# A change to a kernel

A Trainium2 kernel in raw Bass. Each change is traced through the code before it is run; then its result is given, and at the end why.

## The inputs

From the reference program:

~~~python
D_MODEL = 1024
BATCH = 1
SEQ = 256
DEPTH = 1
EPS = 1e-6
D_FF = 2816
MLA_HEADS = 8
MLA_Q_RANK = 384
MLA_KV_RANK = 256
MLA_NOPE = 64
MLA_ROPE = 32
MLA_V = 64
MLA_THETA = 10000.0
MLA_WIDTH = MLA_HEADS * MLA_V
DIL_HEADS = 8
DIL_HEAD_DIM = 64
DIL_PATTERNS = ((128, 1), (512, 4), (2048, 16))
DIL_WIDTH = DIL_HEADS * DIL_HEAD_DIM
ROPE_THETA = 500000.0
ROPE_DIM = DIL_HEAD_DIM // 4
N_BRANCH = 2
Q_BLOCK = 128
NEG = -1e30
IN_SPLITS = (MLA_Q_RANK, MLA_KV_RANK, MLA_ROPE, DIL_WIDTH, DIL_WIDTH, DIL_WIDTH, N_BRANCH * D_MODEL)
IN_DIM = int(sum(IN_SPLITS))
GRID_W = 64
CTX_LEN = 256
CONV_W = 3
M_HEADS = 4
M_HEAD_DIM = 128
M_WIDTH = M_HEADS * M_HEAD_DIM
M_CHUNK = 64
A_HEADS = 4
A_SUB_DIM = 64
A_V_DIM = 2 * A_SUB_DIM
A_WIDTH = A_HEADS * A_V_DIM
ROPE_BASE = 10000.0
ROPE_FREQS = A_SUB_DIM // 4
S_HEADS = 8
S_HEAD_DIM = 64
S_WIDTH = S_HEADS * S_HEAD_DIM
S_GROUPS = 2
S_STATE = 128
S_CHUNK = 64
S_CONV_DIM = S_WIDTH + 2 * S_GROUPS * S_STATE
N_BRANCH_2 = 3
def setup_inputs(seed=0):
    out = dict(first_inputs(seed))
    for name, value in second_inputs(seed + 1).items():
        if name != "x":
            out[name + "_2"] = value
    return out
def setup_inputs(seed=0):
    import zlib
    import numpy as np
    out = dict(_drawn_inputs(seed))
    spreads = {}
    factors = {'ffn2_post_g': 3.69,
     'b_mod_2': 3.35,
     'norm1_g_2': 6.407,
     'norm2_g_2': 5.452,
     'm_conv_w_2': 3.408,
     'm_conv_b_2': 200.0,
     'm_igate_b_2': 200.0,
     'm_fgate_b_2': 2.906,
     'm_norm_g_2': 21.651,
     'a_qnorm_g_2': 8.0,
     'a_knorm_g_2': 8.0,
     'a_lambda_2': 8.0,
     'a_subln_g_2': 22.159,
     's_conv_b_2': 25.104,
     's_d_2': 200.0,
     's_norm_g_2': 8.0}
    for name, (base, spread) in spreads.items():
        noise = np.random.default_rng([zlib.crc32(name.encode()), seed]).standard_normal(out[name].shape)
        drawn = base * np.exp(spread * noise) if base else spread * noise
        out[name] = __import__('jax').numpy.asarray(drawn.astype(out[name].dtype))
    for name, factor in factors.items():
        out[name] = (out[name] * factor).astype(out[name].dtype)
    return out
~~~

## The kernel

This version passes the check below. Parts that the changes do not touch are left out, as marked.

~~~python
from contextlib import ExitStack
import numpy as np
import concourse.bass as bass
from concourse import mybir
F32 = mybir.dt.float32
F32R = mybir.dt.float32r
I32 = mybir.dt.int32
ALU = mybir.AluOpType
ACT = mybir.ActivationFunctionType
AX_X = mybir.AxisListType.X
P = 128
T = 256
TT = 2 * T
D = 1024
DC = D // P
FF = 2816
FC = FF // P
TILE = 1024
RING = 6
# ... lines 20 to 23 left out
SCALE_MLA = float(NOPE + ROPE_D) ** -0.5
# ... lines 25 to 72 left out
ORDER = weight_order()
NT = len(ORDER)
AT = {(m, n): t for t, (m, _, n) in enumerate(ORDER)}
def columns(names):
    at, n = {}, 0
    for name, width in names:
        at[name] = n
        n += width
    return at, n
VEC, NVEC = columns([
# ... lines 83 to 93 left out
def table_constants():
# ... lines 95 to 118 left out
    place = np.stack([t // grid_w, t % grid_w]).astype(np.float32)
# ... lines 120 to 153 left out
    at, n = {}, start
    for name, width in names:
        at[name] = (n, width)
        n += width
    return at, n
MEM, END_COMMON = regions([
# ... lines 160 to 163 left out
ARENA_1, END_1 = regions([
# ... lines 165 to 167 left out
ARENA_2, END_2 = regions([
    ("mq", 1024), ("mk", 2048), ("mv", 2048), ("mo", 1024), ("mst", 1536), ("ym", 1024),
    ("sx", 2048), ("sB", 1024), ("sC", 512), ("sz", 1024), ("ys", 1024), ("xdt", 4096), ("sg", 3072),
    ("t0", 512), ("tc", 1024), ("rowm", 512), ("rowl", 256)], END_COMMON)
ATT, _ = regions([("aq", 1024), ("ak", 2048), ("av", 2048), ("mo", 1024), ("ya", 1024)], ARENA_2["mq"][0])
ROWS, END_ROWS = regions([
    ("raw", 512), ("z", 512), ("sp", 512), ("da", 512), ("b", 512), ("m", 512), ("r0", 512),
    ("colr", 2048)], ARENA_2["xdt"][0])
# ... lines 176 to 181 stand in the diff
SQUARES = {"q_norm": 3, "kv_norm": 2}
SQ_BASE = {name: sum(SQUARES.get(m, 4) for m in NORMS[:i]) for i, name in enumerate(NORMS)}
SCALED = ["ffn1_pre", "mix_pre", "ffn2_pre", "norm2"]
POSTS = ["ffn1_post", "mix_post", "ffn2_post"]
FFNS = ["1", "2", "3"]
BANKED = ([f"cq{n}" for n in range(3)] + [f"ckv{n}" for n in range(2)] + ["kr"]
# ... lines 188 to 208 left out
def tile_of(name):
    for m in ("g1_", "g2_"):
        if name.startswith(m):
            return AT[(m[:2], int(name[3:]))]
    if name == "uk3":
        return AT[("uk", 0)]
    if name.startswith("m1_"):
        return AT[("wb", int(name[3:]) // 2)]
    if name.startswith("m2_"):
        return AT[("ws", int(name[3]) // 2)]
    if name == "rows":
        return AT[("rows", 0)]
    return AT[(name.rstrip("0123456789"), int(name[len(name.rstrip("0123456789")):]))]
def two_blocks(nc, dram):
    with ExitStack() as ctx:
# ... lines 224 to 227 left out
        psum = ctx.enter_context(nc.psum_tensor("psum", [P, 8, 512], F32))
        sems = {}
        def S(name):
            if name not in sems:
                sems[name] = ctx.enter_context(nc.semaphore(name))
            return sems[name]
        def place(at, width):
            if at < SPLIT_AT:
                return low[:, at:at + width]
            return high[:, at - SPLIT_AT:at - SPLIT_AT + width]
# ... lines 238 to 243 left out
        ring = view(MEM, "ring", RING)
        h = view(MEM, "h", DC)
        u1 = place(MEM["u"][0], DC * T).rearrange("p (a b) -> p a b", a=DC)
        u2 = view(MEM, "u", DC)
        vec = view(MEM, "vec")
        cst = view(MEM, "cst")
        gates = view(MEM, "gates", 24)
# ... lines 251 to 256 stand in the diff
        root = view(MEM, "root")
        inv = view(MEM, "inv")
        ones = view(MEM, "ones")
        small = view(MEM, "small")
        modc = view(MEM, "modc", 48)
        sq = place(MEM["scratch"][0], 2048).rearrange("p (a b) -> p a b", a=DC)
# ... lines 263 to 268 left out
        gmod = small[:, 80:104]
# ... lines 270 to 284 left out
        def v(name, i=0, a=0, b=P):
            return vec[a:b, VEC[name] + i:VEC[name] + i + 1]
# ... lines 287 to 293 left out
        cq, ckv, kr = A1("cq", 3), A1("ckv", 2), A1("kr")
        wuq, wkr = A1("wuq", 3), A1("wkr", 8)
        q, kh, qd, kd = A1("q", 8), A1("kh", 8), A1("qd", 4), A1("kd", 4)
        va, vd = A1("va", 2), A1("vd", 2)
        prob, probt = A1("p", 2, 2), A1("pt", 2, 2)
# ... lines 299 to 304 stand in the diff
        xdt = A2("xdt").rearrange("p (d s f) -> p d s f", d=2, s=4)
        sg = A2("sg").rearrange("p (g s t) -> p g s t", g=2, s=6)
        t0, tc = A2("t0", 4), A2("tc").rearrange("p (j s r) -> p j s r", j=4, s=4)
        rowm, rowl = A2("rowm", 2), A2("rowl")
        conv_dst = {"mk": mk, "mq": mq, "sx": sx, "sb": sB, "sc": sC}
# ... lines 310 to 326 left out
        def bank_free(eng, name):
            i = BANK_AT[name]
            if i >= 2:
                eng.wait_ge(S(f"bank{i % 2}_read"), i // 2)
        def product_ready(eng, name):
            if name in SMALL_AT:
                eng.wait_ge(S("small_products"), SMALL_AT[name] + 1)
            else:
                eng.wait_ge(S("tiles_used"), tile_of(name) + 1)
# ... lines 336 to 339 left out
        def bank(name):
            return psum[:, PJ[BANK_AT[name] % 2], :]
# ... lines 342 to 345 left out
        def _(sp_):
            sp_.dma_start(h, dram["x"]).then_inc(S("x_loaded"), 16)
            for s in range(RING):
                sp_.dma_start(ring[:, s, :], dram["stream"][s]).then_inc(S(f"slot{s}_loaded"), 16)
            with sp_.Fori(1, NT // RING) as i:
                for s in range(RING):
                    sp_.wait_ge(S("tiles_used"), (i - 1) * RING + s + 1)
                    sp_.dma_start(ring[:, s, :], dram["stream"][bass.ds(i * RING + s, 1)].rearrange("a p n -> (a p) n"))\
                       .then_inc(S(f"slot{s}_loaded"), 16)
            for t in range(NT // RING * RING, NT):
                sp_.wait_ge(S("tiles_used"), t - RING + 1)
                sp_.dma_start(ring[:, t % RING, :], dram["stream"][t]).then_inc(S(f"slot{t % RING}_loaded"), 16)
# ... lines 358 to 362 left out
        def _(pe):
            def tile_wait(t, more=0):
                pe.wait_ge(S(f"slot{t % RING}_loaded"), more * 16 + 16 * (t // RING + 1))
                return ring[:, t % RING, :]
            def cols(t, out, rhs, more=0, chunk_ready=lambda k: None):
                w = tile_wait(t, more)
                for k in range(DC):
# ... lines 370 to 375 stand in the diff
            def split_product(out, w, cols_, x, start, stop, **kw):
                (w_hi, w_lo), (x_hi, x_lo) = w, x
# ... lines 378 to 383 stand in the diff
                    pe.wait_ge(S("roots"), i)
                for k in range(n):
                    step = k if name in SQUARES else k // 2
# ... lines 387 to 394 stand in the diff
                    if hid is not None:
                        pe.wait_ge(S("hidden_ready"), hid)
                    for a in range(2):
# ... lines 398 to 404 left out
                        mm.then_inc(S("tiles_used"), 1)
                def down(par, t, hid, first, last, more=0):
# ... lines 407 to 412 left out
                    mm.then_inc(S("tiles_used"), 1)
                for par in range(2):
                    gate_up(par, 2 * par)
                if k == 1:
                    pe.wait_ge(S("residual"), 16)
# ... lines 418 to 442 left out
            def wide(name, toks, lhs, banks):
                for kk in range(4):
                    w = tile_wait(AT[(name, kk)])
                    for n in range(toks):
                        for j in range(2):
                            mm = pe.matmul(psum[:, banks[n], :], lhs(2 * kk + j, n), w[:, j * 512:(j + 1) * 512],
                                           start=kk + j == 0, stop=kk + j == 4)
                    mm.then_inc(S("tiles_used"), 1)
# ... lines 451 to 453 left out
            sums_wide("ffn1_post")
            pe.wait_ge(S("tables_loaded"), 64)
            modulation(0, 18, 0)
            sums_wide("mix_pre")
            u1k = lambda k: u1[:, k, :]
# ... lines 459 to 468 stand in the diff
                mm = pe.matmul(bank("kr")[64:96, 0:T], wkr[:, k, :], u1[:, k, :], start=k == 0, stop=k == DC - 1)
# ... lines 470 to 481 stand in the diff
                pe.matmul(bank(name), c("rot_dil", P), x[:, 2 * (n % 2):2 * (n % 2) + 2, :],
                          start=True, stop=True).then_inc(S("small_products"), 1)
            w = tile_wait(AT[("uk", 0)])
            pe.wait_ge(S("kv_scaled"), 2)
            for n in range(4):
# ... lines 487 to 493 left out
                mm.then_inc(S("tiles_used" if n == 3 else "small_products"), 1)
            w = tile_wait(AT[("uv", 0)])
# ... lines 496 to 499 left out
            mm.then_inc(S("tiles_used"), 1)
# ... lines 501 to 567 left out
            for n in range(8):
                name = f"m1_{n}"
                bank_free(pe, name)
                for s, (m, o, last) in enumerate([("wa", oa, n % 2), ("wb", ob, n % 2)]):
                    w = tile_wait(AT[(m, n // 2)])
# ... lines 573 to 578 left out
                    if last:
                        mm.then_inc(S("tiles_used"), 1)
# ... lines 581 to 583 left out
            for n in range(8):
                pe.wait_ge(S("merged"), 8)
                cols(AT[("out1", n)], acc[n], lambda k: merged1[:, k, :])
            sums_wide("mix_post")
            modulation(18, 36, 1)
            sums_wide("ffn2_pre")
            ffn(1)
# ... lines 591 to 618 stand in the diff
                mm = pe.transpose(psum[:, 0, s * P:(s + 1) * P], r0[:, s * P:(s + 1) * P], ident)
            mm.then_inc(S("cols_turned"), 1)
            pe.wait_ge(S("cols_in"), 2)
            for j in range(4):
                for s in range(4):
                    i = 4 * j + s
                    mm = pe.transpose(psum[:, 1 + i // 8, i % 8 * 64:i % 8 * 64 + 64],
# ... lines 626 to 632 stand in the diff
                    pe.wait_ge(S("cols_copied"), 3)
                else:
                    pe.wait_ge(S("m_scores_copied"), hd)
                for s in range(4):
                    mm = pe.matmul(psum[:, 2 + s // 2, s % 2 * T:(s % 2 + 1) * T], mk[:, hd, s * P:(s + 1) * P],
# ... lines 638 to 662 left out
            for i in range(8):
                if i < 7:
# ... lines 665 to 670 stand in the diff
            pe.wait_ge(S("conv_done"), 16)
            for g in range(2):
# ... lines 673 to 812 left out
            for n in range(8):
                for s, (m, o) in enumerate([("wm", ym), ("wat", ya), ("ws", ys)]):
# ... lines 815 to 819 left out
                    w = tile_wait(AT[(m, n // 2)])
# ... lines 821 to 824 left out
                    if s == 0 and n % 2:
                        mm.then_inc(S("tiles_used"), 1)
                    if s == 1:
                        mm.then_inc(S("small_products"), 1)
                    if s == 2:
                        if n % 2:
                            mm.then_inc(S("tiles_used"), 2)
# ... lines 832 to 840 left out
        def _(act):
            steps = [0]
            def link(ins):
# ... lines 844 to 853 stand in the diff
                if i:
                    act.wait_ge(S("inverses"), i)
                act.activation(root, half_bank(SUMS, 0), ACT.Sqrt, scale=1.0 / features, bias=eps)\
                   .then_inc(S("roots"), 1)
            def input_uppers(k, name, count, before=lambda n: None):
                for n in range(DC):
                    before(n)
                    act.wait_ge(S(name), count + n + 1)
                    act.activation(u_hi[:, n, :], u1[:, n, :], ACT.Copy).then_inc(S("input_upper"), 1)
# ... lines 863 to 865 left out
            def upper(k, j, more=0):
                t = AT[(f"gate{FFNS[k]}", 0)] + j
                act.wait_ge(S(f"slot{t % RING}_loaded"), more * 16 + 16 * (t // RING + 1))
                if k or j >= RING or not isinstance(more, int):
                    act.wait_ge(S("tiles_used"), more * RING + (t - RING + 1))
# ... lines 871 to 893 left out
            def ffn(k):
                base = FC * k
                def gate(par, f, reuse, more=None):
                    used = AT[(f"up{FFNS[k]}", f)] + 1 if more is None else \
                        more * RING + (AT[(f"up{FFNS[k]}", 2 + par)] + 1)
                    act.wait_ge(S("tiles_used"), used)
# ... lines 900 to 903 left out
            def ffn_conv():
                base = 2 * FC
                def gate(par, f, reuse, more=None):
                    used = AT[("up3", f)] + 1 if more is None else more * RING + (AT[("up3", 2 + par)] + 1)
                    act.wait_ge(S("tiles_used"), used)
                    act.wait_ge(S("hidden_ready"), f + (base - 1))
                    for s, dst in enumerate((cg, ca)):
                        act.activation(dst[:, par, :], half_bank(PJ[par], s), ACT.Identity,
                                       scale=vec[:, bass.ds(f + (VEC["fconv"] + FC * (2 + s)), 1)])\
                           .then_inc(S("conv_centers"), 1)
# ... lines 914 to 919 stand in the diff
            act.dma_start(vec, dram["vec"]).then_inc(S("tables_loaded"), 16)
            act.dma_start(cst, dram["cst"]).then_inc(S("tables_loaded"), 16)
# ... lines 922 to 937 left out
            def post_squares(name, last_tile, scale=1.0):
                squares(name, lambda k: psum[:, k, :], lambda k: act.wait_ge(S("tiles_used"), last_tile + 1), scale)
                take_root(name, D)
            post_squares("ffn1_post", AT[("down1", FC - 1)])
            squares("mix_pre", lambda k: h[:, 2 * k:2 * k + 2, :], lambda k: act.wait_ge(S("residual"), 2 * k + 2))
            act.activation(row_exp, v("row_alog"), ACT.Exp).then_inc(S("early"), 1)
            act.wait_ge(S("lam_sums"), 1)
            act.activation(lam[:, 2:4], lam[:, 0:2], ACT.Exp).then_inc(S("early"), 1)
# ... lines 946 to 966 stand in the diff
                act.activation(vd[:, n, :], psum[:, n, :], ACT.Copy).then_inc(S("vd_copied"), 1)
            for n in range(4):
                copy_bank(f"uk{n}", kh[0:64, 2 * n:2 * n + 2, :], bank(f"uk{n}")[0:64, :])
            act.wait_ge(S("tiles_used"), AT[("uv", 0)] + 1)
            for n in range(2):
                act.activation(va[:, n, :], psum[:, 2 + n, :], ACT.Copy).then_inc(S("va_copied"), 1)
            for n in range(4):
                copy_bank(f"uq{n}", q[0:96, 2 * n:2 * n + 2, :], bank(f"uq{n}")[0:96, :])
            def exps(k):
# ... lines 976 to 979 left out
                for j in range(2):
                    src = sbias[:, k % 2, j, :] if k < 8 else psum[:, k % 2, j * T:(j + 1) * T]
                    act.activation(prob[:, k % 2, j, :], src, ACT.Exp, bias=negmax[:, x + j:x + j + 1],
                                   scale=1.0 if k < 8 else SCALE_MLA, accum_out=den[:, x + j:x + j + 1])\
                       .then_inc(S("exps"), 1)
            def turned(k):
# ... lines 986 to 988 left out
                act.activation(probt[:, k % 2, :, :], psum[:, 2 + k % 2, :], ACT.Copy).then_inc(S("turned_copied"), 1)
# ... lines 990 to 996 left out
            squares("ffn2_pre", lambda k: h[:, 2 * k:2 * k + 2, :], lambda k: act.wait_ge(S("residual"), 8 + 2 * k + 2))
# ... lines 998 to 1005 left out
            squares("ctx", lambda k: ctx_raw[:, 2 * k:2 * k + 2, :], lambda k: act.wait_ge(S("sums"), 8))
            take_root("ctx", D)
            def shift_half(s):
                for n in range(DC):
# ... lines 1010 to 1019 stand in the diff
                wide_ = m in ("mk", "sx") or m == "sb"
                product_ready(act, name)
                table = "mconv" if m in ("mk", "mq") else "sconv"
                dst = conv_dst[m][:, n, :]
                src = bank(name) if wide_ else bank(name)[:, 0:T]
                act.activation(dst, src, ACT.Identity, scale=v(table, 8 + wt)).then_inc(S("conv_center2"), 1)
# ... lines 1026 to 1042 stand in the diff
            act.wait_ge(S("cols_turned"), 2)
            for n in range(2):
                act.activation(tc[:, 2 * n:2 * n + 2], psum[:, 1 + n, :], ACT.Copy).then_inc(S("cols_copied"), 1)
            for n in range(4):
                copy_bank(f"sz{n}", sz[:, n, :], None, ACT.Silu)
            def m_scores(hd):
# ... lines 1049 to 1051 left out
                act.activation(mst[:, 0:4, :], psum[:, 2:4, :], ACT.Copy, scale=SCALE_M).then_inc(S("m_scores_part"), 1)
                act.activation(mst[:, 4:6, :], psum[:, 2, :], ACT.Copy, scale=SCALE_M).then_inc(S("m_scores_copied"), 1)
            def m_exps(i):
# ... lines 1055 to 1060 left out
                act.activation(hidden[:, i % 2, :], psum[:, i % 2, T:TT], ACT.Exp).then_inc(S("m_floor"), 1)
            m_scores(0)
            m_exps(0)
            for i in range(8):
# ... lines 1065 to 1070 left out
                act.activation(silu[:, i % 2, :], psum[:, 6 + i % 2, T:TT], ACT.Abs).then_inc(S("m_abs"), 1)
            for g in range(2):
                act.wait_ge(S("sg_ready"), g + 1)
                act.activation(sg[:, g, 0:4, :], psum[:, 2:4, :], ACT.Copy).then_inc(S("sg_part"), 1)
                act.activation(sg[:, g, 4:6, :], psum[:, 2, :], ACT.Copy).then_inc(S("sg_copied"), 1)
# ... lines 1076 to 1087 left out
            act.activation(sq[:, 0:4, :], ym, ACT.Square).then_inc(S("branch_squares"), 1)
            copy_bank("aq0", aq[:, 0, :])
            act.wait_ge(S("ys_done"), 1)
            act.activation(tmp[:, 0:4, :], ys, ACT.Square).then_inc(S("branch_squares"), 1)
            copy_bank("aq1", aq[:, 1, :])
            act.wait_ge(S("branch_sums"), 1)
            act.activation(tmp[:, 4:8, :], psum[:, 2:4, :], ACT.Sqrt, scale=1.0 / 128, bias=eps).then_inc(S("branch_roots"), 1)
            copy_bank("aq2", aq[:, 2, :])
            act.wait_ge(S("branch_sums"), 2)
            act.activation(hidden, psum[:, 6, :], ACT.Sqrt, scale=1.0 / 256, bias=eps).then_inc(S("branch_roots"), 1)
# ... lines 1098 to 1104 left out
            act.wait_ge(S("tiles_used"), AT[("av", 3)] + 1)
# ... lines 1106 to 1154 left out
        def _(dve):
# ... lines 1156 to 1233 left out
            def ffn_conv():
                base = 2 * FC
                def side(dst, s, par, f, tap):
                    a, b = (slice(1, T), slice(0, T - 1)) if tap == 0 else (slice(0, T - 1), slice(1, T))
                    w = vec[:, bass.ds(f + (VEC["fconv"] + FC * (2 * tap + s)), 1)]
                    dve.scalar_tensor_tensor(out=dst[:, par, a], in0=half_bank(PJ[par], s)[:, b], scalar=w,
                                             in1=dst[:, par, a], op0=ALU.mult, op1=ALU.add).then_inc(S("conv_sides"), 1)
# ... lines 1241 to 1253 left out
            def mod_copy(n0, n1):
                dve.wait_ge(S("tiles_used"), AT[("mod", n1 - 1)] + 1)
# ... lines 1256 to 1272 left out
            dve.tensor_reduce(lam[:, 0:2], lp[:, :, 0, :], AX_X, ALU.add).then_inc(S("lam_sums"), 1)
# ... lines 1274 to 1283 left out
            link(dve.tensor_scalar(turns[:, :, 1, :], turns[:, :, 1, :], 0.25, None, ALU.add))
            link(dve.tensor_scalar(turns, turns, MAGIC, None, ALU.add))
            link(dve.tensor_scalar(turns, turns, -MAGIC, None, ALU.add))
            for part in two_pi_parts():
                link(dve.scalar_tensor_tensor(out=ang, in0=turns, scalar=-part, in1=ang, op0=ALU.mult, op1=ALU.add))
# ... lines 1289 to 1296 stand in the diff
                       lambda n: v("kv_norm", n), "kv_scaled")
            def rotate(x, rows, name, sin, cos, t, heads, done):
                product_ready(dve, name)
                width = heads * T
                rot = bank(name)[rows, 0:width].rearrange("p (a b) -> p a b", a=heads)
# ... lines 1302 to 1306 left out
                dve.tensor_tensor(x, x, tt, ALU.add).then_inc(S(done), 1)
# ... lines 1308 to 1343 left out
            def out(k):
                r = slice(64 * (k % 2), 64 * (k % 2) + 64)
                dve.wait_ge(S("outs"), k + 1)
                dst = ob[r, k // 2, :] if k < 8 else oa[r, (k - 8) // 2, :]
                dve.tensor_copy(dst, psum[r, 6 + k % 2, 0:T]).then_inc(S("outs_copied"), 1)
# ... lines 1349 to 1356 left out
            for n in range(8):
# ... lines 1358 to 1361 left out
                dve.scalar_tensor_tensor(out=rt[:, T:TT], in0=gates[:, 8 + n, :], scalar=1.0, in1=bank(name)[:, T:TT],
                                         op0=ALU.add, op1=ALU.mult).then_inc(read_done(name), 1)
                evacuated(dve, name)
                dve.tensor_tensor(merged1[:, n, :], rt[:, 0:T], rt[:, T:TT], ALU.add).then_inc(S("merged"), 1)
# ... lines 1366 to 1371 left out
            def modulated_gain(n, m, who, g):
                link(dve.scalar_tensor_tensor(out=gmod[:, 8 * n:8 * n + 8], in0=modc[:, m:m + 8, who], scalar=1.0,
                                              in1=vec[:, VEC[g]:VEC[g] + 8], op0=ALU.add, op1=ALU.mult))
# ... lines 1375 to 1387 stand in the diff
                for s in range(2):
                    o = T * (1 - s if swap else s)
                    ins = dve.tensor_copy(raw[a:a + 32, o:o + T], rows[a:a + 32, s * T:(s + 1) * T])
                    if a == 96 and s == 1:
                        ins.then_inc(read_done("rows"), 1)
# ... lines 1393 to 1395 left out
            dve.tensor_scalar(z, raw, c("sign", 1), row_bias, ALU.mult, ALU.add).then_inc(S("rows_z"), 1)
            def conv(i):
# ... lines 1398 to 1401 left out
                dst = conv_dst[m][:, n, :]
                src = bank(name) if wide_ else bank(name)[:, 0:T]
                if wide_:
                    dst, src = (a.rearrange("p (s t) -> p s t", s=2) for a in (dst, src))
                lo, hi = ((slice(None), slice(None), slice(0, T - 1)), (slice(None), slice(None), slice(1, T))) if wide_ \
# ... lines 1407 to 1410 left out
                dve.scalar_tensor_tensor(out=dst[lo], in0=src[hi], scalar=v(table, 16 + wt), in1=dst[lo], op0=ALU.mult,
                                         op1=ALU.add).then_inc(read_done(name), 1)
# ... lines 1413 to 1422 left out
            dve.scalar_tensor_tensor(out=r0[0:64, :], in0=bank("ish")[0:64, :], scalar=v("row_ibias", 0, 0, 64),
                                     in1=bsum[0:64, :], op0=ALU.add, op1=ALU.subtract).then_inc(read_done("ish"), 1)
# ... lines 1425 to 1435 left out
            dve.wait_ge(S("colr_zero"), 1)
            for j in range(4):
# ... lines 1438 to 1442 left out
                link(dve.tensor_tensor_scan(colr[96:P, j, b + 1:TT], one(TT - b - 1, 96), da[96:P, b:TT - 1],
                                            0.0, ALU.mult, ALU.add))
                ins = dve.tensor_scalar(colr[96:P, j, b - CHUNK:b], rowl[96:P, j * CHUNK:b], -1.0, None, ALU.mult)
                if j < 3:
                    link(ins)
                else:
# ... lines 1449 to 1454 stand in the diff
                if i == 0:
                    dve.wait_ge(S("cols_copied"), 1)
# ... lines 1457 to 1459 left out
                dve.tensor_tensor(arg[:, i % 2], psum[:, i % 2, 0:T].unsqueeze(1).broadcast_to([P, 4, T]),
                                  t0[:, :, row:row + 1].broadcast_to([P, 4, T]), ALU.add).then_inc(S("m_args"), 1)
# ... lines 1462 to 1466 left out
            def m_out(i):
# ... lines 1468 to 1471 left out
                dst = inv if d else ym[:, hd, :]
                dve.tensor_tensor(dst, psum[:, 6 + d, 0:T], silu[:, d, :], ALU.mult).then_inc(S("m_out"), 1)
# ... lines 1474 to 1491 left out
            def s_args(hd):
                dve.wait_ge(S("s_rows"), hd + 1)
                dve.wait_ge(S("cols_copied"), 3)
                for d in range(2):
# ... lines 1496 to 1499 left out
                    dve.tensor_tensor(arg[:, d].rearrange("p s (j t) -> p s j t", j=4),
                                      row.unsqueeze(1).broadcast_to([P, 4, 4, CHUNK]),
                                      col.broadcast_to([P, 4, 4, CHUNK]), ALU.add).then_inc(S("s_args"), 1)
# ... lines 1503 to 1567 left out
            def a_combine(i):
# ... lines 1569 to 1573 left out
                dve.scalar_tensor_tensor(out=prob2[:, i % 2, 0, :], in0=prob2[:, i % 2, 1, :], scalar=rden[:, x + 1:x + 2],
                                         in1=prob2[:, i % 2, 0, :], op0=ALU.mult, op1=ALU.add).then_inc(S("a_probs"), 1)
# ... lines 1576 to 1595 left out
            for n in range(8):
                for s in range(3):
# ... lines 1598 to 1600 left out
                    dst = hidden[:, s, :] if s < 2 else silu[:, 0, :]
# ... lines 1602 to 1609 left out
                dve.tensor_tensor(merged2[:, n, :], hidden[:, 0, :], silu[:, 0, :], ALU.add).then_inc(S("merged"), 1)
# ... lines 1611 to 1613 left out
            dve.wait_ge(S("tiles_used"), AT[("out2", 7)] + 1)
            for n in range(DC):
                dve.scalar_tensor_tensor(out=h[:, n, :], in0=acc[n], scalar=mhalf[:, n:n + 1], in1=h[:, n, :],
                                         op0=ALU.mult, op1=ALU.add).then_inc(S("added"), 1)
            dve.wait_ge(S("added"), 8)
            begin_feed_forward(2, "norm2", (), range(4, RING), lambda n: gmod[:, 16 + n:17 + n], "prescaled")
            ffn_conv()
            dve.wait_ge(S("tiles_used"), AT[("down3", FC - 1)] + 1)
            for n in range(DC):
                dve.scalar_tensor_tensor(out=h[:, n, :], in0=acc[n], scalar=modc[:, 40 + n, 0:1], in1=h[:, n, :],
# ... lines 1624 to 1632 stand in the diff
                sgn = 1 - 2 * d
# ... lines 1634 to 1639 stand in the diff
                for d in range(2):
                    causal("s", 2 * hd + d, d, d)
# ... lines 1642 to 1650 left out
def _stream(x):
# ... lines 1652 to 1654 left out
    rows = np.zeros((D, P), np.float32)
# ... lines 1656 to 1734 left out
~~~

## The check

Each version is built for the chip and then run in the instruction-level simulator with its race detector on. The run must end, and the outputs must be finite and agree with the reference within bounds. A version can fail by a data race, a semaphore race, a deadlock, NaN or inf, wrong values, a read of memory that it has not written, or a refusal by the build. The simulator fills memory that was never written with NaN and refuses most reads of bytes that still belong to an earlier tile. The race detector takes semaphore waits and drains, with what follows from them, as order. Queue order serves between TensorE's matmuls and transposes, except in the row-tile case below; on another engine it does not order a compute instruction's write after an earlier compute instruction's read, whatever the distance. It also counts as data races, when nothing orders them, two engines on one PSUM bank and 32-partition quadrant, reads included; two matmuls from different row tiles of one tiling mode into one bank and quadrant; and two Pool instructions in which different Q7 cores both read or both write the same 16 partitions, the cores being counted from each operand's start partition. A wait on an engine's compute instruction covers its earlier compute instructions. Most reads of SBUF or PSUM bytes last written under another tensor's name are refused, padding included.

## Change 1, to the kernel above

~~~diff
--- before.py
+++ after.py
@@ -176,6 +176,10 @@
 PARTS, END_PARTS = regions([("ring_hi", RING * TILE), ("ring_lo", RING * TILE), ("u_hi", DC * T), ("u_lo", DC * T),
                             ("hidden_hi", 2 * T), ("hidden_lo", 2 * T)], 0)
 assert SPLIT_AT + END_PARTS <= min(ARENA_1["tab"][0], ARENA_2["sz"][0])
+assert END_1 + DC * T <= END_2
+SPLIT_TILES = list(range(AT[("cq", 0)], AT[("dv", 3)] + 1)) + list(range(AT[("rows", 0)], AT[("sz", 3)] + 1))
+SPLIT_1 = AT[("dv", 3)] + 1 - AT[("cq", 0)]
+SPLIT_INDEX = {t: i for i, t in enumerate(SPLIT_TILES)}
 NORMS = ["ffn1_pre", "ffn1_post", "mix_pre", "q_norm", "kv_norm", "mix_post", "ffn2_pre", "ffn2_post",
          "ctx", "norm1", "norm2"]
 NORM_AT = {name: i for i, name in enumerate(NORMS)}
@@ -251,6 +255,15 @@
         ctx_raw = place(ARENA_2["sz"][0], DC * T).rearrange("p (a b) -> p a b", a=DC)
         hidden = view(MEM, "hidden", 2)
         silu = view(MEM, "silu", 2)
+        own_parts = nc.alloc_sbuf_tensor_at("own_parts", [P, RING * TILE], F32R, offset=start + 4 * MEM["ring"][0])
+        u_parts = nc.alloc_sbuf_tensor_at("u_parts", [P, DC * TT], F32R, offset=start + 4 * MEM["u"][0])
+        scratch_parts = nc.alloc_sbuf_tensor_at("scratch_parts", [P, DC * TT], F32R, offset=start + 4 * MEM["scratch"][0])
+        late_parts = nc.alloc_sbuf_tensor_at("late_parts", [P, DC * T], F32R, offset=start + 4 * END_1)
+        tile_lo = own_parts[:, :].rearrange("p (a b) -> p a b", a=RING)
+        p1_hi = u_parts[:, DC * T:2 * DC * T].rearrange("p (a b) -> p a b", a=DC)
+        p1_lo = late_parts[:, :].rearrange("p (a b) -> p a b", a=DC)
+        p2_hi = scratch_parts[:, :].rearrange("p (s c t) -> p c s t", s=2, c=DC)
+        p2_lo = u_parts[:, :].rearrange("p (c s t) -> p c s t", c=DC, s=2)
         ring_hi, ring_lo, u_hi, u_lo, hidden_hi, hidden_lo = (
             parts[:, a:a + width].rearrange("p (a b) -> p a b", a=n)
             for (a, width), n in zip(PARTS.values(), (RING, RING, DC, DC, 2, 2)))
@@ -299,6 +312,7 @@
         oa, ob, tab, sbias, rt = A1("oa", 4), A1("ob", 4), A1("tab", 4), A1("sb", 2, 2), A1("rt")
         merged1 = A1("merged1", 8)
         merged2 = tmp
+        sq_late = place(ARENA_2["xdt"][0], DC * T).rearrange("p (a b) -> p a b", a=DC)
         mq, mk, mv, mo = A2("mq", 4), A2("mk", 4), A2("mv", 4), A2("mo", 4)
         mst, ym = A2("mst", 6), A2("ym", 4)
         sx, sB, sC, sz, ys = A2("sx", 4), A2("sB", 2), A2("sC", 2), A2("sz", 4), A2("ys", 4)
@@ -370,6 +384,16 @@
                     chunk_ready(k)
                     mm = pe.matmul(out, w[:, k * P:(k + 1) * P], rhs(k), start=k == 0, stop=k == DC - 1)
                 mm.then_inc(S("tiles_used"), 1)
+            def split_weights(t):
+                i = SPLIT_INDEX[t]
+                pe.wait_ge(S("weights_split"), i + 1)
+                return ring_hi[:, i % RING, :], tile_lo[:, t % RING, :]
+            def split_cols(t, out, hi, lo, chunk_ready=lambda k: None):
+                w = split_weights(t)
+                for k in range(DC):
+                    chunk_ready(k)
+                    mm = split_product(out, w, slice(k * P, (k + 1) * P), (hi(k), lo(k)), k == 0, k == DC - 1)
+                mm.then_inc(S("tiles_used"), 1)
             def split_tile(k, j, more=0):
                 pe.wait_ge(S("lower_ready"), more * RING + (3 * FC * k + j + 1))
                 return ring_hi[:, j % RING, :], ring_lo[:, j % RING, :]
@@ -378,6 +402,17 @@
                 pe.matmul(out, w_hi[:, cols_], x_hi, start=start, stop=False, **kw)
                 pe.matmul(out, w_hi[:, cols_], x_lo, start=False, stop=False, **kw)
                 return pe.matmul(out, w_lo[:, cols_], x_hi, start=False, stop=stop, **kw)
+            def split_wide(name, toks, hi, lo, banks):
+                for kk in range(4):
+                    w_hi, w_lo = split_weights(AT[(name, kk)])
+                    for n in range(toks):
+                        for j in range(2):
+                            k, cols_ = 2 * kk + j, slice(j * 512, (j + 1) * 512)
+                            out = psum[:, banks[n], :]
+                            pe.matmul(out, hi(k, n), w_hi[:, cols_], start=k == 0, stop=False)
+                            pe.matmul(out, hi(k, n), w_lo[:, cols_], start=False, stop=False)
+                            mm = pe.matmul(out, lo(k, n), w_hi[:, cols_], start=False, stop=k == DC - 1)
+                    mm.then_inc(S("tiles_used"), 1)
             def sums(name, chunk, n):
                 i = NORM_AT[name]
                 if i:
@@ -387,8 +422,8 @@
                     pe.wait_ge(S("squares"), SQ_BASE[name] + step + 1)
                     mm = pe.matmul(half_bank(SUMS, 0), ones, chunk(k), start=k == 0, stop=k == n - 1)
                 mm.then_inc(S("sums"), 1)
-            def sums_wide(name):
-                sums(name, lambda k: sq[:, k, :], DC)
+            def sums_wide(name, squared=sq):
+                sums(name, lambda k: squared[:, k, :], DC)
             def ffn(k):
                 base = FC * k
                 def gate_up(par, t, more=0, hid=None):
@@ -459,10 +494,13 @@
             def project(name, out=None, rhs=u1k, **kw):
                 bank_free(pe, name)
                 cols(tile_of(name), bank(name)[:, 0:T] if out is None else out, rhs, **kw)
+            def split_project(name, out=None, hi=lambda k: p1_hi[:, k, :], lo=lambda k: p1_lo[:, k, :], **kw):
+                bank_free(pe, name)
+                split_cols(tile_of(name), bank(name)[:, 0:T] if out is None else out, hi, lo, **kw)
             for n in range(3):
-                project(f"cq{n}", chunk_ready=lambda k: pe.wait_ge(S("scaled"), DC + k + 1))
+                split_project(f"cq{n}", chunk_ready=lambda k: pe.wait_ge(S("input_parts"), k + 1))
             for n in range(2):
-                project(f"ckv{n}")
+                split_project(f"ckv{n}")
             bank_free(pe, "kr")
             pe.wait_ge(S("small_weights"), 32)
             for k in range(DC):
@@ -470,12 +508,13 @@
             mm.then_inc(S("small_products"), 1)
             sums("q_norm", lambda k: sq[:, k, :], 3)
             for n in range(4):
-                project(f"dq{n}")
+                split_project(f"dq{n}")
             sums("kv_norm", lambda k: sq[:, 3 + k, :], 2)
             for n in range(4):
-                project(f"dk{n}")
+                split_project(f"dk{n}")
             pe.wait_ge(S("residual"), 8)
-            wide("dv", 2, lambda k, n: u1[:, k, n * P:(n + 1) * P], (0, 1))
+            split_wide("dv", 2, lambda k, n: p1_hi[:, k, n * P:(n + 1) * P], lambda k, n: p1_lo[:, k, n * P:(n + 1) * P],
+                       (0, 1))
             for n, (x, name) in enumerate([(qd, "rdq0"), (qd, "rdq1"), (kd, "rdk0"), (kd, "rdk1")]):
                 bank_free(pe, name)
                 evacuated(pe, *(f"{name[1:3]}{2 * (n % 2) + a}" for a in range(2)))
@@ -591,28 +630,32 @@
             sums_wide("ffn2_post")
             sums_wide("ctx")
             modulation(36, 48, 2)
-            sums_wide("norm1")
+            sums_wide("norm1", sq_late)
             both = lambda k: u2[:, k, :]
             lat = lambda k: u2[:, k, T:TT]
-            project("rows", bank("rows"), both, chunk_ready=lambda k: pe.wait_ge(S("modulated"), DC + k + 1))
-            for n in range(4):
-                project(f"mk{n}", bank(f"mk{n}"), both)
-            for n in range(4):
-                project(f"mq{n}", None, lat)
+            both_parts = (lambda k: p2_hi[:, k], lambda k: p2_lo[:, k])
+            lat_parts = (lambda k: p2_hi[:, k, 1], lambda k: p2_lo[:, k, 1])
+            split_project("rows", bank("rows"), *both_parts,
+                          chunk_ready=lambda k: pe.wait_ge(S("input_parts"), 2 * DC + k + 1))
+            for n in range(4):
+                split_project(f"mk{n}", bank(f"mk{n}"), *both_parts)
+            for n in range(4):
+                split_project(f"mq{n}", None, *lat_parts)
             bank_free(pe, "ish")
             evacuated(pe, "rows")
             pe.matmul(bank("ish")[0:64, :], ident[:, 16:80], raw[:, :], start=True, stop=True)\
               .then_inc(S("small_products"), 1)
             pe.wait_ge(S("residual"), 24)
-            wide("mv", 4, lambda k, n: u2[:, k, n * P:(n + 1) * P], (0, 1, 2, 3))
-            for n in range(4):
-                project(f"mo{n}", None, lat)
-            for n in range(4):
-                project(f"sx{n}", bank(f"sx{n}"), both)
+            split_wide("mv", 4, lambda k, n: p2_hi[:, k, n // 2, n % 2 * P:(n % 2 + 1) * P],
+                       lambda k, n: p2_lo[:, k, n // 2, n % 2 * P:(n % 2 + 1) * P], (0, 1, 2, 3))
+            for n in range(4):
+                split_project(f"mo{n}", None, *lat_parts)
+            for n in range(4):
+                split_project(f"sx{n}", bank(f"sx{n}"), *both_parts)
             for n in range(2):
-                project(f"sb{n}", bank(f"sb{n}"), both)
+                split_project(f"sb{n}", bank(f"sb{n}"), *both_parts)
             for n in range(2):
-                project(f"sc{n}", None, lat)
+                split_project(f"sc{n}", None, *lat_parts)
             pe.wait_ge(S("mv_copied"), 4)
             pe.wait_ge(S("cols_in"), 1)
             for s in range(4):
@@ -626,7 +669,7 @@
                                       colr[64:P, j, s * P:(s + 1) * P], ident[64:P, 64:P])
             mm.then_inc(S("cols_turned"), 1)
             for n in range(4):
-                project(f"sz{n}", None, lat)
+                split_project(f"sz{n}", None, *lat_parts)
             def m_scores(hd):
                 if hd == 0:
                     pe.wait_ge(S("conv_done"), 8)
@@ -665,6 +708,8 @@
                     m_rows(i + 1)
                 if i % 2 == 1 and i < 7:
                     m_scores(i // 2 + 1)
+                if i == 0:
+                    pe.wait_ge(S("input_whole"), 1)
                 project(f"g2_{i}", None, lat)
                 m_sums(i)
             pe.wait_ge(S("m_scores_copied"), 4)
@@ -844,10 +889,10 @@
                 steps[0] += 1
                 ins.then_inc(S("scalar_steps"), 1)
                 act.wait_ge(S("scalar_steps"), steps[0])
-            def squares(name, chunk2, ready, scale=1.0):
+            def squares(name, chunk2, ready, scale=1.0, to=sq):
                 for k in range(4):
                     ready(k)
-                    act.activation(sq[:, 2 * k:2 * k + 2, :], chunk2(k), ACT.Square, scale=scale).then_inc(S("squares"), 1)
+                    act.activation(to[:, 2 * k:2 * k + 2, :], chunk2(k), ACT.Square, scale=scale).then_inc(S("squares"), 1)
             def take_root(name, features):
                 i = NORM_AT[name]
                 act.wait_ge(S("sums"), i + 1)
@@ -914,6 +959,11 @@
                     act.wait_ge(S("conv_sides"), f * 4 + 3)
                     act.activation(silu[:, par, :], cg[:, par, :], ACT.Silu).then_inc(S("silus"), 1)
                 feed_forward(2, gate)
+            def weight_upper(i):
+                t = SPLIT_TILES[i]
+                act.wait_ge(S(f"slot{t % RING}_loaded"), 16 * (t // RING + 1))
+                act.wait_ge(S("tiles_used"), t - RING + 1)
+                act.activation(ring_hi[:, i % RING, :], ring[:, t % RING, :], ACT.Copy).then_inc(S("weight_uppers"), 1)
             def copy_bank(name, dst, src=None, func=ACT.Copy, **kw):
                 product_ready(act, name)
                 act.activation(dst, bank(name)[:, 0:T] if src is None else src, func, **kw).then_inc(read_done(name), 1)
@@ -946,21 +996,31 @@
             act.wait_ge(S("angles_ready"), 1)
             act.activation(tab, ang, ACT.Sin).then_inc(S("tab_ready"), 1)
             act.preload_act_table(ACT.Sqrt)
+            weight_upper(0)
             take_root("mix_pre", D)
+            for n in range(DC):
+                act.wait_ge(S("scaled"), DC + n + 1)
+                act.activation(p1_hi[:, n, :], u1[:, n, :], ACT.Copy).then_inc(S("input_uppers"), 1)
+            for i in range(1, 4):
+                weight_upper(i)
             for n in range(3):
+                weight_upper(n + 4)
                 product_ready(act, f"cq{n}")
                 act.activation(sq[:, n, :], bank(f"cq{n}")[:, 0:T], ACT.Square).then_inc(S("squares"), 1)
                 copy_bank(f"cq{n}", cq[:, n, :])
             for n in range(2):
+                weight_upper(n + 7)
                 product_ready(act, f"ckv{n}")
                 act.activation(sq[:, 3 + n, :], bank(f"ckv{n}")[:, 0:T], ACT.Square).then_inc(S("squares"), 1)
                 copy_bank(f"ckv{n}", ckv[:, n, :])
             copy_bank("kr", kr[64:96, :], bank("kr")[64:96, 0:T])
             take_root("q_norm", Q_RANK)
             for n in range(4):
+                weight_upper(n + 9)
                 copy_bank(f"dq{n}", qd[:, n, :])
             take_root("kv_norm", KV_RANK)
             for n in range(4):
+                weight_upper(n + 13)
                 copy_bank(f"dk{n}", kd[:, n, :])
             act.wait_ge(S("tiles_used"), AT[("dv", 3)] + 1)
             for n in range(2):
@@ -1010,10 +1070,16 @@
                     act.wait_ge(S("prescaled"), 8 * s + n + 1)
                     x = u2[:, n, s * T:(s + 1) * T]
                     act.activation(x, x, ACT.Identity, bias=modc[:, n, 1 - s:2 - s]).then_inc(S("modulated"), 1)
-            squares("norm1", lambda k: h[:, 2 * k:2 * k + 2, :], lambda k: act.wait_ge(S("residual"), 16 + 2 * k + 2))
+                    act.wait_ge(S("modulated"), DC * s + n + 1)
+                    act.activation(p2_hi[:, n, s], x, ACT.Copy).then_inc(S("input_uppers"), 1)
+            squares("norm1", lambda k: h[:, 2 * k:2 * k + 2, :], lambda k: act.wait_ge(S("residual"), 16 + 2 * k + 2),
+                    to=sq_late)
             shift_half(0)
+            weight_upper(SPLIT_1)
             take_root("norm1", D)
             shift_half(1)
+            for i in range(1, 5):
+                weight_upper(SPLIT_1 + i)
             def conv(i, between=None):
                 m, n, wt = CONV[i]
                 name = f"{m}{n}"
@@ -1026,17 +1092,22 @@
                 evacuated(act, name)
                 act.activation(dst, dst, ACT.Silu, bias=v(table + "_b", wt)).then_inc(S("conv_done"), 1)
             for i in range(8):
+                weight_upper(SPLIT_1 + i + 5)
                 conv(i)
             act.wait_ge(S("rows_z"), 1)
             link(act.activation(sp, z, ACT.Abs))
             link(act.activation(sp, sp, ACT.Exp, scale=-1.0))
             act.activation(sp, sp, ACT.Ln, bias=1.0).then_inc(S("rows_log"), 1)
+            for i in range(13, 17):
+                weight_upper(SPLIT_1 + i)
             act.wait_ge(S("tiles_used"), AT[("mv", 3)] + 1)
             for n in range(4):
                 act.activation(mv[:, n, :], psum[:, n, :], ACT.Copy).then_inc(S("mv_copied"), 1)
             for n in range(4):
+                weight_upper(SPLIT_1 + 17 + n)
                 copy_bank(f"mo{n}", mo[:, n, :], None, ACT.Tanh, scale=0.5)
             for i in range(8, 16):
+                weight_upper(SPLIT_1 + 13 + i)
                 conv(i)
             act.wait_ge(S("cols_turned"), 1)
             act.activation(t0, psum[:, 0, :], ACT.Copy).then_inc(S("cols_copied"), 1)
@@ -1289,8 +1360,17 @@
             link(dve.tensor_scalar(ang[:, :, 1, :], ang[:, :, 1, :], float(np.pi / 2), None, ALU.add))
             dve.tensor_scalar(ang, ang, 3.1415925, -3.1415925, ALU.min, ALU.max).then_inc(S("angles_ready"), 1)
             mod_copy(0, 18)
+            def input_lower(i, dst, whole, upper_):
+                dve.wait_ge(S("input_uppers"), i + 1)
+                dve.tensor_tensor(dst, whole, upper_, ALU.subtract).then_inc(S("input_parts"), 1)
+            def input_lower_1(n):
+                input_lower(n, p1_lo[:, n, :], u1[:, n, :], p1_hi[:, n, :])
+            def input_lower_2(s, n):
+                input_lower(DC * (1 + s) + n, p2_lo[:, n, s], u2[:, n, s * T:(s + 1) * T], p2_hi[:, n, s])
             scale_into("mix_pre", [u1[:, n, :] for n in range(DC)], [h[:, n, :] for n in range(DC)],
-                       lambda n: v("mix_pre", n), "scaled")
+                       lambda n: v("mix_pre", n), "scaled", lambda n: input_lower_1(n - 2) if n >= 2 else None)
+            input_lower_1(DC - 2)
+            input_lower_1(DC - 1)
             scale_into("q_norm", [cq[:, n, :] for n in range(3)], [cq[:, n, :] for n in range(3)],
                        lambda n: v("q_norm", n), "q_scaled")
             scale_into("kv_norm", [ckv[:, n, :] for n in range(2)], [ckv[:, n, :] for n in range(2)],
@@ -1375,13 +1455,17 @@
             modulated_gain(0, 8, 1, "norm1")
             modulated_gain(1, 8, 0, "norm1")
             scale_into("ctx", [u2[:, n, 0:T] for n in range(DC)], [ctx_raw[:, n, :] for n in range(DC)],
-                       lambda n: gmod[:, n:n + 1], "prescaled")
+                       lambda n: gmod[:, n:n + 1], "prescaled", lambda n: input_lower_2(0, n - 2) if n >= 2 else None)
+            input_lower_2(0, DC - 2)
+            input_lower_2(0, DC - 1)
             mod_copy(36, 48)
             dve.wait_ge(S("mod_ready"), 3)
             modulated_gain(2, 32, 0, "norm2")
             link(dve.tensor_scalar(mhalf, modc[:, 16:24, 0], 0.5, None, ALU.mult))
             scale_into("norm1", [u2[:, n, T:TT] for n in range(DC)], [h[:, n, :] for n in range(DC)],
-                       lambda n: gmod[:, 8 + n:9 + n], "prescaled")
+                       lambda n: gmod[:, 8 + n:9 + n], "prescaled", lambda n: input_lower_2(1, n - 2) if n >= 2 else None)
+            input_lower_2(1, DC - 2)
+            input_lower_2(1, DC - 1)
             product_ready(dve, "rows")
             rows = bank("rows")
             for a, swap in ((0, False), (64, False), (32, True), (96, True)):
@@ -1449,6 +1533,11 @@
                     ins.then_inc(S("cols_in"), 1)
             for i in range(8, 16):
                 conv(i)
+            dve.wait_ge(S("tiles_used"), AT[("sz", 3)] + 1)
+            for s in (1, 0):
+                dve.tensor_tensor(u2[:, :, s * T:(s + 1) * T], p2_lo[:, :, s], p2_hi[:, :, s], ALU.add)\
+                   .then_inc(S("input_whole"), 1)
+            dve.wait_ge(S("input_whole"), 2)
             def m_args(i):
                 hd, d = i // 2, i % 2
                 dve.wait_ge(S("m_rows"), i + 1)
@@ -1624,9 +1713,18 @@
                                          op0=ALU.mult, op1=ALU.add).then_inc(S("result_ready"), 1)
         @block.gpsimd
         def _(pool):
+            def weight_lower(i):
+                t = SPLIT_TILES[i]
+                pool.wait_ge(S("weight_uppers"), i + 1)
+                pool.tensor_tensor(tile_lo[:, t % RING, :], ring[:, t % RING, :], ring_hi[:, i % RING, :], ALU.subtract)\
+                    .then_inc(S("weights_split"), 1)
+            for i in range(SPLIT_1):
+                weight_lower(i)
             pool.wait_ge(S("residual"), 16)
             pool.dma_start(ctx_raw, dram["ctx"]).then_inc(S("ctx_loaded"), 16)
+            pool.wait_ge(S("weights_split"), SPLIT_1)
             pool.memset(colr[64:P], 0.0).then_inc(S("colr_zero"), 1)
+            pool.wait_ge(S("colr_zero"), 1)
             def causal(name, n, x, d):
                 pool.wait_ge(S(f"{name}_args"), n + 1)
                 a = arg[:, x, 2:4, :] if d == 0 else arg[:, x, 0:2, :]
@@ -1634,6 +1732,9 @@
                 pool.affine_select(out=a, in_=a, compare_op=ALU.is_ge, fill=NEG, base=0,
                                    pattern=[[-sgn * P, 2], [sgn, T]], channel_multiplier=-sgn)\
                     .then_inc(S(f"{name}_masked"), 1)
+            for i in range(SPLIT_1, len(SPLIT_TILES)):
+                weight_lower(i)
+            pool.wait_ge(S("weights_split"), len(SPLIT_TILES))
             for i in range(8):
                 causal("m", i, i % 2, i % 2)
             for hd in range(8):
~~~

### Trace

1. The diff, in order.
 - Constants: `END_1 + DC * T <= END_2`, SPLIT_TILES, SPLIT_1, SPLIT_INDEX.
 - New SBUF names over old bytes: own_parts (ring), u_parts (u), scratch_parts (scratch), late_parts (END_1 on), all F32R. sq_late lies on xdt.
 - PE: split_weights, split_cols and split_wide replace cols/wide for cq..dv and rows..sz. sums_wide takes a source. A wait on input_whole precedes g2_0.
 - ACT: weight_upper (semaphore weight_uppers); p1_hi and p2_hi copies (input_uppers); norm1 squares go to sq_late.
 - DVE: input_lower (input_parts); u2 rebuilt (input_whole).
 - Pool: weight_lower (weights_split), around the colr memset.

2. Do the tile counts agree? The first set is cq 3, ckv 2, dq 4, dk 4, dv 4, so 17. ACT issues index 0, then 1..3, 4..6, 7..8, 9..12, 13..16: 17. The second set is rows 1, mk 4, mq 4, mv 4, mo 4, sx 4, sb 2, sc 2, sz 4, so 29. ACT issues 0, 1..4, 5..12, 13..16, 17..20, and `SPLIT_1 + 13 + i` for i = 8..15, which is 21..28: 29. The PE issue order matches both lists.

3. Is tile_lo, the same bytes as ring, overwritten too early? weight_lower writes slot t%6 in place. It waits `weight_uppers` i+1, so ACT's read is complete. PE waits `weights_split` i+1, and so transitively the load. The next DMA into the slot waits for `tiles_used`, hence for PE's reads. The DMA writes under ring's name again, so each name is written before it is read.

4. Is ring_hi[i%6] reused safely? Its former user inside a set is tile t-6, and ACT waits `t - RING + 1`, the count at which that tile is used. PE's use came after Pool's read. For i = 17 (slot 5) the wait reaches the modulation tiles after the second feed-forward, so those readers are finished. Which named regions lie under ring_hi is in lines left out. The assert forces 17408 words (6144·2 + 2048·2 + 512·2) below sz, which is 12288 words into arena 2, so at least 5120 common words lie under parts. A 6144-word gates region there would fit; nothing printed shows it.

5. Can ACT deadlock against PE in set 1? With cq0 as base c, weight_upper(6) needs tiles_used c+1, so cq0. It is issued in trip n=2 after cq0 and cq1 were copied. weight_upper(9) needs ckv0, whose copy preceded it. weight_upper(16), in trip n=3 of dk, needs c+11 tiles, so dk1, which was copied in trip 1. Nothing waits on a later ACT instruction.

6. Set 2, with rows as r. weight_upper 5..12 precede conv 0..7; index 12 needs tile r+6, mq1, which is conv 5, while it is issued before conv 7. Index 16 needs r+10, mv1, whose weights are index 10, already issued. mv's banks need only `residual`. Index 20 needs r+14, mo1, copied in trip 1. Index 28 needs r+22, sb1, conv 13, issued before conv 15. No cycle.

7. Do input parts deadlock? DVE at scale trip n calls lower(n-2), waiting input_uppers n-1. ACT makes that after `scaled` for n-2, which DVE issued two trips earlier. The last two lowers follow the loop. In block 2, `prescaled` and shift_half pair the same way at indices 8..15 and 16..23. PE's rows waits 17..24, covering both halves. Whether the hook of scale_into runs before or after its write is left out, but either is behind by two.

8. Are p1 and p2 written before PE reads, and under their names? p1_hi is u's second 2048 words, disjoint from u1, which stays intact for kr and g1. Each p1_lo chunk waits on its p1_hi. For p2_lo, the (c s t) layout equals u2's, so `u2 - p2_hi` is in place; ACT's copy of x completed by input_uppers. ACT also waits `modulated` before rereading x.

9. scratch_parts covers sq's bytes. Could p2_hi overwrite the ctx squares under PE? The first p2_hi needs `prescaled`, which needs the ctx root, which needs the ctx sums, so PE has read them. That p2_hi takes sq's bytes is why norm1 squares move to sq_late. Those 2048 words cover raw, z, sp, da but stop short of colr at xdt+3584. DVE writes raw after the rows product, issued behind the norm1 sums on PE, so that read is ordered. ctx_raw ends where xdt begins (sz 1024 + ys 1024).

10. The u2 rebuild: DVE waits `tiles_used` through sz3, so every PE read of p2 is complete. It writes s=1 first, then s=0, and PE's g2_0 waits input_whole 1, exactly the T:TT half it reads. The low name is written before that read. Could DVE's wait hang? sz needs ACT's copies, which need cols_turned; those transposes need cols_in, which DVE set before conv 8..15. No cycle. The s=0 half is read later by PE behind DVE's m_args, after its own wait at 2.

11. The later write to scratch from ym (`sq[:, 0:4, :]`) comes after m_out, hence after the rebuild read p2_hi. late_parts, at END_1, is dead after dv; the ctx DMA waits residual 16, after it.

12. Pool: all operands are SBUF on 128 partitions from 0, so each Q7 core keeps its own 16 partitions; the Trainium skill's cross-core hazard for consecutive Pool instructions does not arise. Successive slots differ, and reuse goes through tiles_used and weight_uppers. The memset of colr precedes set 2, so colr_zero cannot be held by it.

13. Operand shapes: p2_hi[:, k] is [128, 2, 256] into a [128, 512] bank, a form that rdq already uses. The stationary p2 slice is [128, 128], `n // 2` choosing s. split_wide starts at k=0 only and stops on the last of three products at k=7: one group per bank. Output is 512 fp32, one bank, within the PSUM rule of the Trainium skill.

14. Weighing. Counts, waits and names close. The riskiest new access is ACT's ring_hi writing over bytes of a region not printed, and scratch_parts' second half; in-place tile_lo is closed by `pool.wait_ge(S("weight_uppers"), i + 1)` and PE's `weights_split` wait. No printed line leads to a failure, so a pass is forecast, with the left-out memory map as the remaining doubt.

Verdict before the run: it passes the check (chance of passing: 73 in 100).

### Result

The version passed the check.

## Why change 1 passed

A near version failed with a data race:

~~~text
RaceCondition: Serialization hazard (Pool instruction with Q7 core 0 writing SBUF partitions 64-79 then Pool instruction with Q7 core 4 writing SBUF partitions 64-79): the earlier instruction is Pool instruction #24 and engine Pool is only synchronized with Pool instructions through #22 when the current instruction issues; two Q7 cores both reading, or both writing, the same 16 SBUF partitions at the same time can corrupt data and hang the Pool engine (seen on trn2 hardware). Make the Pool engine wait for the earlier instruction's completion before it issues the current one.
Earlier instruction:
[cut]
~~~

From that version to this one:

~~~diff
--- before.py
+++ after.py
@@ -1723,5 +1723,7 @@
             pool.wait_ge(S("residual"), 16)
             pool.dma_start(ctx_raw, dram["ctx"]).then_inc(S("ctx_loaded"), 16)
+            pool.wait_ge(S("weights_split"), SPLIT_1)
             pool.memset(colr[64:P], 0.0).then_inc(S("colr_zero"), 1)
+            pool.wait_ge(S("colr_zero"), 1)
             def causal(name, n, x, d):
                 pool.wait_ge(S(f"{name}_args"), n + 1)
@@ -1733,4 +1735,5 @@
             for i in range(SPLIT_1, len(SPLIT_TILES)):
                 weight_lower(i)
+            pool.wait_ge(S("weights_split"), len(SPLIT_TILES))
             for i in range(8):
                 causal("m", i, i % 2, i % 2)
~~~

The change puts Pool's full-width subtractions on both sides of a Pool memset that starts at partition 64. The cores are counted from the operand's start (settled rule). So in `pool.memset(colr[64:P], 0.0)` core 0 writes partitions 64-79. In `weight_lower`, whose operands start at 0, core 4 writes them. The message states the rule: two cores must not write the same 16 partitions in unordered Pool instructions. The Trainium skill's GPSIMD page adds that consecutive Pool instructions are no barrier between cores.

The near version lacked `pool.wait_ge(S("colr_zero"), 1)`. Its message has core 0 first and core 4 second, so #24 is the memset, the only Pool instruction that early whose operand starts at partition 64, and the later instruction is a full-width `weight_lower` of the second set, likely the first. That instruction's own wait, `weight_uppers`, does not cover the memset. The added wait does.

The opposite pair, first-set subtractions then memset, is now closed outright by `pool.wait_ge(S("weights_split"), SPLIT_1)`. The message already had Pool synchronized through #22. This pair was likely ordered before through Pool's wait for `residual` 16: that count follows the mix output, which follows PE's dv products, and those wait for the `weights_split` increments; some of those lines are left out.

On a chip. No chip run of this version is shown, and a pass in the simulator leaves that open.

The trace in hindsight. The forecast was right, but the place that decides was closed for a wrong reason. Step 12 is false: "all operands are SBUF on 128 partitions from 0". `colr[64:P]` covers 64 partitions from 64, so core 0 writes 64-79, which core 4 writes in `weight_lower`. The hazard does arise, and `pool.wait_ge(S("colr_zero"), 1)` closes it; step 12 never cites that wait.

The other counts hold when recounted: 17 and 29 tiles, 17408 and 12288 words, 5120 between them. Step 4's placement of ring_hi rested on left-out regions; step 6's pairing of conv indices with names rested on the unprinted CONV; step 10's order for the s=0 half rested partly on left-out lines. The pass settles these doubts for the simulator.

To carry over. When a change adds Pool work around an existing Pool instruction, note each operand's start partition and count the Q7 cores from it; where starts differ and the partitions overlap, look for a wait on the earlier instruction's completion, in both directions.
